# A change to a kernel

A Trainium2 kernel in raw Bass. Each change is traced through the code before it is run; then its result is given, and at the end why.

## The inputs

From the reference program:

~~~python
D_MODEL = 1024
BATCH = 1
SEQ = 512
DEPTH = 1
DEC_BATCH = 8
DEC_SEQ = 4
PAST_LEN = 2048
PAGE_SIZE = 128
LRU_WIDTH = D_MODEL // 2
LRU_BLOCKS = 8
LRU_BLOCK_W = LRU_WIDTH // LRU_BLOCKS
CONV_W = 4
RG_C = 8.0
ATTN_WIDTH = D_MODEL - LRU_WIDTH
HEAD_DIM = 64
N_HEADS = ATTN_WIDTH // HEAD_DIM
IDX_HEADS = 8
IDX_DIM = 64
TOPK_MAX = 256
QBLOCK = 128
D_FF = 4 * D_MODEL
ROPE_THETA = 10000.0
EPS = 1e-6
PROJ_SIZES = (LRU_WIDTH, LRU_WIDTH, ATTN_WIDTH, ATTN_WIDTH, ATTN_WIDTH, IDX_HEADS * IDX_DIM, IDX_DIM, IDX_HEADS)
D_IN_PROJ = sum(PROJ_SIZES)
kernel_name = 'hymba_rglru_dsa_step'
_drawn_inputs = setup_inputs
def setup_inputs(seed: int = 0) -> dict:
    key = jax.random.key(seed)
    ks = jax.random.split(key, 24)
    n_pages = PAST_LEN // PAGE_SIZE
    n_pool = (DEC_BATCH * n_pages * 5) // 4
    nrm = lambda k, shape, s: jax.random.normal(k, shape, jnp.float32) * s
    page_table = jax.random.permutation(ks[0], n_pool)[:DEC_BATCH * n_pages].reshape(DEC_BATCH, n_pages).astype(jnp.int32)
    u = jax.random.uniform(ks[1], (DEPTH, LRU_WIDTH), jnp.float32, 0.9, 0.999)
    a0 = u ** (1.0 / RG_C)
    lam = jnp.log(a0 / (1.0 - a0))
    return {
        'x_prompt': nrm(ks[2], (BATCH, SEQ, D_MODEL), 1.0),
        'x_sample': nrm(ks[3], (DEC_BATCH, DEC_SEQ, D_MODEL), 1.0),
        'cache_k': nrm(ks[4], (DEPTH, n_pool, PAGE_SIZE, N_HEADS, HEAD_DIM), 1.0),
        'cache_v': nrm(ks[5], (DEPTH, n_pool, PAGE_SIZE, N_HEADS, HEAD_DIM), 1.0),
        'cache_kidx': nrm(ks[6], (DEPTH, n_pool, PAGE_SIZE, IDX_DIM), 1.0),
        'state_h': nrm(ks[7], (DEPTH, DEC_BATCH, LRU_WIDTH), 0.5),
        'state_conv': nrm(ks[8], (DEPTH, DEC_BATCH, CONV_W - 1, LRU_WIDTH), 1.0),
        'page_table': page_table,
        'g_pre_mix': 1.0 + nrm(ks[9], (DEPTH, D_MODEL), 0.02),
        'w_in': nrm(ks[10], (DEPTH, D_MODEL, D_IN_PROJ), D_MODEL ** -0.5),
        'conv_w': nrm(ks[11], (DEPTH, CONV_W, LRU_WIDTH), CONV_W ** -0.5),
        'conv_b': nrm(ks[12], (DEPTH, LRU_WIDTH), 0.01),
        'w_a': nrm(ks[13], (DEPTH, LRU_BLOCKS, LRU_BLOCK_W, LRU_BLOCK_W), LRU_BLOCK_W ** -0.5),
        'b_a': nrm(ks[14], (DEPTH, LRU_WIDTH), 0.01),
        'w_i': nrm(ks[15], (DEPTH, LRU_BLOCKS, LRU_BLOCK_W, LRU_BLOCK_W), LRU_BLOCK_W ** -0.5),
        'b_i': nrm(ks[16], (DEPTH, LRU_WIDTH), 0.01),
        'lam': lam,
        'w_out': nrm(ks[17], (DEPTH, D_MODEL, D_MODEL), D_MODEL ** -0.5),
        'g_post_mix': 1.0 + nrm(ks[18], (DEPTH, D_MODEL), 0.02),
        'g_pre_ffn': 1.0 + nrm(ks[19], (DEPTH, D_MODEL), 0.02),
        'w_ff1': nrm(ks[20], (DEPTH, D_MODEL, D_FF), D_MODEL ** -0.5),
        'w_ff2': nrm(ks[21], (DEPTH, D_FF, D_MODEL), D_FF ** -0.5),
        'g_post_ffn': 1.0 + nrm(ks[22], (DEPTH, D_MODEL), 0.02),
    }
def setup_inputs(seed=0):
    import zlib
    import numpy as np
    out = dict(_drawn_inputs(seed))
    spreads = {}
    factors = {'b_a': 22.439, 'b_i': 8.0, 'g_post_mix': 10.704, 'g_pre_ffn': 39.181, 'g_post_ffn': 58.803}
    for name, (base, spread) in spreads.items():
        noise = np.random.default_rng([zlib.crc32(name.encode()), seed]).standard_normal(out[name].shape)
        drawn = base * np.exp(spread * noise) if base else spread * noise
        out[name] = __import__('jax').numpy.asarray(drawn.astype(out[name].dtype))
    for name, factor in factors.items():
        out[name] = (out[name] * factor).astype(out[name].dtype)
    return out
~~~

## The kernel

This version passes the check below. Parts that the changes do not touch are left out, as marked.

~~~python
from contextlib import ExitStack
import concourse.bass as bass
from concourse import mybir
P = 128
F32 = mybir.dt.float32
F32R = mybir.dt.float32r
I32 = mybir.dt.int32
ALU = mybir.AluOpType
ACT = mybir.ActivationFunctionType
AX_X = mybir.AxisListType.X
D_MODEL = 1024
SEQ = 512
# ... lines 13 to 49 left out
PIECE = KT * P
AHEAD = 3
HT = FT // 2
KH = KT // 2
BLOCK = PIECE // 2
LATE = ("S2", "S1", "S3", "S4", "A22")
SUMS = ("S2", "S4")
VALUES = ("T2", "T1", "T3", "T4", "B22")
SECOND = ("M6", "M5", "M7", "M4", "M3")
def done(name, j):
    if name in ("M1", "M2"):
        return 2 * j + (1 if name == "M1" else 2)
    return 2 * HT + 5 * j + SECOND.index(name) + 1
# ... lines 63 to 86 left out
def build(nc, xT_d, par_d, w_in_d, w_value_d, w_kw_d, w_out_d, w_mlp_d, wgate_d, ck_d, cv_d, ci_d, steps_d, pages_d,
          ident_d, rope_d, causal_d, ind_d, newmask_d, keyoff_d, yT_d, kT_d, v_d, kiT_d, lru_d):
    with ExitStack() as ctx:
        def sb(name, shape, dt=F32):
            return ctx.enter_context(nc.sbuf_tensor(name, shape, dt))
        def sem(name):
            return ctx.enter_context(nc.semaphore(name))
# ... lines 94 to 104 left out
        wring = region("wring", [P, 2, 4096])
        arena = region("arena", [P, 17872])
        scp = region("scp", [P, 1152])
# ... lines 108 to 110 left out
        hn_lo = over("hn_lo", [P, KT, NT], "regQ", 0)
        h_rest = over("h_rest", [P, 2 * FT, HALF], "arena", 0)
        value3 = over("value3", [P, 2 * KT, HALF], "regM", 0)
        value4 = over("value4", [P, KT, HALF], "lx", NT)
        raw_at = (("scp", 0), ("wring", 4096), ("wring", 4096 + PIECE), ("wring", 0))
        hi_at = (("qbd", 0), ("wring", 4096 + 2 * PIECE), ("wring", 4096 + 3 * PIECE), ("wring", PIECE))
        w_raw = [over(f"w_raw{s}", [P, PIECE], *raw_at[s], dt=F32) for s in range(4)]
        w_lo = [over(f"w_lo{s}", [P, PIECE], *raw_at[s]) for s in range(4)]
        w_hi = [over(f"w_hi{s}", [P, PIECE], *hi_at[s]) for s in range(4)]
        nh_low = over("nh_low", [P, 4, NT], "regM", 4 * NT)
        nh_high = over("nh_high", [P, 4, NT], "arena", 17864 - 4 * NT)
        nh_lo = over("nh_lo", [P, KT, NT], "regR", 0)
        x_hi = [over(f"x_hi{m}", [P, KT, P], "wring", 4096 + m * PIECE) for m in range(CT)]
        x_lo = [over(f"x_lo{m}", [P, KT, P], "wring", m * PIECE) for m in range(CT)]
        mix_lo = over("mix_lo", [P, KT, NT], "regM", 0)
        mix_low = over("mix_low", [P, CT, NT], "arena", 12960)
        mix_high = [over("mix_high0", [P, CT, HALF], "lx", NT), over("mix_high1", [P, CT, HALF], "arena", 3 * 2048)]
        wo_at = [("qbd", 0)] + [("arena", m * PIECE) for m in range(6)] + [("arena", 17864 - PIECE)]
        wo_hi = [over(f"wo_hi{m}", [P, KT, P], *wo_at[m]) for m in range(KT)]
        def mix_hi(k, hf):
            return mix_low[:, k, hf * HALF:(hf + 1) * HALF] if k < CT else mix_high[hf][:, k - CT, :]
        def wo_lo(m):
            return (x_lo if m < CT else x_hi)[m % CT]
        def nh_hi(k):
            return nh_low[:, k, :] if k < 4 else nh_high[:, k - 4, :]
        smask = over("smask", [P, ROW], "arena", 3 * 2048 + 2 * ROW)
        kwrow = sb("kwrow", [P, 5, 72])
        wgate = region("wgate", [P, 2, CT, P])
        ident = sb("ident", [P, P])
        averager = sb("averager", [P, P])
        causal = sb("causal", [P, P])
        ind = sb("ind", [P, GRP, P])
        ind_r = sb("ind_r", [P, GRP, P], F32R)
        wT = sb("wT", [NS, GRP, P])
        wm = sb("wm", [P, GRP, NS])
        newmask = sb("newmask", [P, NS])
        par = sb("par", [P, NPAR])
        keyoff = sb("keyoff", [P, 1])
# ... lines 149 to 155 stand in the diff
        s3_at = [("wring", 2 * PIECE + BLOCK), ("kw_diag", 0), ("wring", 5 * PIECE + BLOCK)]
        places = {"S2": a11_at, "S4": a12_at, "S3": s3_at, "A22": a22_at, "S1": s1_at}
        b_raw = {b: [over(f"{b}_raw{i}", [P, BLOCK], *at, dt=F32) for i, at in enumerate(ats)] for b, ats in places.items()}
        b_lo = {b: [over(f"{b}_lo{i}", [P, BLOCK], *at) for i, at in enumerate(ats)] for b, ats in places.items()}
        hi_places = {"S2": [("qbd", 0), ("wring", 6 * PIECE + BLOCK)], "S1": [("qbd", BLOCK), ("wring", 0)],
                     "S3": [("wring", 4 * PIECE), ("wring", BLOCK)], "S4": [("wring", 4 * PIECE + BLOCK), ("wring", PIECE)],
# ... lines 162 to 167 stand in the diff
        top = sb("top", [P, TOPK_S])
        least = sb("least", [P, 1])
        counts = sb("counts", [P, 2])
        counts4 = sb("counts4", [NS, CHUNKS, 2])
        room4 = sb("room4", [NS, CHUNKS])
        room = sb("room", [P, 1])
        pack = sb("pack", [P, CT, 36])
        sp = sb("sp", [P, 8 * CT])
        eps = sb("eps", [P, 1])
        root_eps = sb("root_eps", [P, 1])
        steps = sb("steps", [1, KSTEPS * 4], I32)
        stat = sb("stat", [P, 4, 4])
        sstat = sb("sstat", [P, GRP, 8])
        def tiles(region, n=KT):
            return region[:, 0:n * NT].rearrange("p (k t) -> p k t", t=NT)
        xT = tiles(regX)
        hnT = tiles(regR)
        mixT = tiles(regM)
        sqT = tiles(regQ)
        xgT = tiles(regM)
        cos_r, sin_r, rstd_in = (regQ[:, i * NT:(i + 1) * NT] for i in range(4, 7))
        oT = tiles(regR)
        fT = tiles(regM)
        qiT, qT = (regQ[:, i * CT * NT:(i + 1) * CT * NT].rearrange("p (k t) -> p k t", t=NT) for i in range(2))
        S = regX[:, 0:GRP * NKEY].rearrange("p (g c) -> p g c", g=GRP)
        R = regM[:, 0:GRP * NKEY].rearrange("p (g c) -> p g c", g=GRP)
        spare = regM[:, 0:4 * NT]
        lists = spare[0:NS, 0:CHUNKS * TOPK_S].rearrange("q (c i) -> q c i", c=CHUNKS)
        merged = [spare[0:NS, (4 + 2 * i) * TOPK_S:(6 + 2 * i) * TOPK_S] for i in range(2)]
        above, upto = spare[:, 0:ROW], spare[:, ROW:2 * ROW]
        at = 0
        def carve(n):
            nonlocal at
            at += n
            return arena[:, at - n:at]
        kv = carve(3 * 2048).rearrange("p (s b c) -> p s b c", s=3, b=4)
        k_slot = [kv[:, 2], regQ[:, 0:2048].rearrange("p (b c) -> p b c", b=4), kv[:, 0], kv[:, 1]]
        v_slot = [kv[:, 2], kv[:, 0], kv[:, 1], regX[:, 0:2048].rearrange("p (b c) -> p b c", b=4)]
# ... lines 206 to 248 left out
        w_tile = [[wring[:, s, m * PIECE:(m + 1) * PIECE].rearrange("p (k c) -> p k c", k=KT) for m in range(CT)] for s in range(2)]
        w_value = wring[:, 1, :].rearrange("p (k c) -> p k c", k=KT)
# ... lines 251 to 349 left out
        piece_in = [sem(f"piece_in{s}") for s in range(4)]
# ... lines 351 to 358 left out
        prod_mm = sem("prod_mm")
# ... lines 360 to 365 left out
        a11_in = [sem(f"a11_in{i}") for i in range(2)]
        late_in = [sem(f"late_in{i}") for i in range(2)]
        s1_base = [sem(f"s1_base{i}") for i in range(2)]
        s3_base = [sem(f"s3_base{i}") for i in range(2)]
# ... lines 370 to 377 left out
        def a_block(name, j):
            return w_mlp_d[j + (HT if name in ("A21", "A22") else 0)][:, slice(0, BLOCK) if name in ("A11", "A21") else slice(BLOCK, PIECE)]
# ... lines 380 to 388 left out
        block = ctx.enter_context(nc.Block())
        N_CONST = 8
        def load_tiles(eng, block, tiles):
            slot = TILE_SLOT[block]
            src = w_out_d[(block - OUT0) * CT:(block - OUT0 + 1) * CT] if block >= OUT0 else w_in_d[block * CT:(block + 1) * CT]
            for m in tiles:
                eng.dma_start(wring[:, slot, m * PIECE:(m + 1) * PIECE], src[m]).then_inc(w_in[slot][m], 16)
        @block.sync
        def _(eng):
# ... lines 398 to 410 left out
            eng.dma_start(wgate[:, :, :, :], wgate_d).then_inc(const_in, 16)
            load_tiles(eng, Q, range(CT))
            page_regs = [eng.alloc_register(f"page{b4}") for b4 in range(4)]
            def stream(s, slot, landed, table, freed, uses):
                eng.load(page_regs, steps[0:1, bass.ds(s * 4, 4)])
                page = [eng.snap(r, min_val=0, max_val=NPOOL - 1) for r in page_regs]
                if freed is not None:
                    eng.wait_ge(freed, uses)
                for b4 in range(4):
                    eng.dma_start(slot[:, b4, :], table[bass.ds(page[b4], 1), :, :].rearrange("a p c -> p (a c)")).then_inc(landed, 16)
            def keys(s, slot, freed, uses):
                stream(s, k_slot[slot], kv_in[slot], ck_d, freed, uses)
            def values(s, slot, freed, uses):
                stream(s, v_slot[slot], v_in[slot], cv_d, freed, uses)
            def index_keys(j):
                eng.load(page_regs, steps[0:1, j * 4:(j + 1) * 4])
                rows, cols = HD * (j // 8), P * (j % 8)
                for b4 in range(4):
                    page = eng.snap(page_regs[b4], min_val=0, max_val=NPOOL - 1)
                    eng.dma_start(kidxT[0][rows:rows + HD, b4, cols:cols + P],
                                  ci_d[bass.ds(page, 1), :, :].rearrange("a d k -> (a d) k")).then_inc(kidx_in[0], 16)
            eng.wait_ge(steps_in, 16)
            for j in range(NPG):
                index_keys(j)
            keys(0, 0, None, 0)
            eng.wait_ge(qis_rd, 1)
            keys(1, 1, pi_mm, 24)
            keys(2, 2, kd_mm, 5)
            keys(3, 3, kd_mm, 5)
            with eng.Fori(0, KSTEPS // SLOTS - 1) as i:
                for j in range(SLOTS):
                    keys(i * SLOTS + (SLOTS + j), j, k_mm, i * SLOTS + (j + 1))
            values(0, 0, k_mm, KSTEPS - 3)
            values(1, 1, k_mm, KSTEPS - 1)
            values(2, 2, k_mm, KSTEPS)
            values(3, 3, st_tr, 5)
            with eng.Fori(0, KSTEPS // SLOTS - 1) as i:
                for j in range(SLOTS):
                    values(i * SLOTS + (SLOTS + j), j, v_mm, i * SLOTS + (j + 1))
# ... lines 450 to 456 stand in the diff
            eng.wait_ge(gemm_mm, E_WO + 13)
            piece(1, 1)
            piece(2, 2)
            eng.wait_ge(gemm_mm, E_WO + 16)
            piece(3, 3)
            for n in range(4, HT):
# ... lines 463 to 469 stand in the diff
                    load("S3", 1)
            eng.wait_ge(prod_mm, done("M2", 12))
# ... lines 472 to 486 stand in the diff
                    load("S1", j + 3)
                    eng.wait_ge(prod_mm, done("M7", j))
                    load("S3", j + 3)
# ... lines 490 to 496 stand in the diff
            eng.wait_ge(prod_mm, done("M3", HT - 1))
            piece(3, FT + 3)
            for i in range(4, 2 * FT):
                eng.wait_ge(piece_mm, i - 3)
                piece(i % 4, FT + i % FT)
            for k in range(KT):
                eng.wait_ge(y_rd, KT + k + 1)
                eng.dma_start(yT_d[:, k, half_cols[1]], xT[:, k, half_cols[1]]).then_inc(stored, 16)
            eng.wait_ge(state_stored, 16 * 4)
            eng.wait_ge(ki_stored, 16)
            eng.wait_ge(first_stored, 16 * KT)
            eng.wait_ge(stored, 16 * KT)
        ci_rows = ci_d.rearrange("n d k -> (n d) k")
        @block.gpsimd
        def _(eng):
            steps = [0]
            def link(ins):
                steps[0] += 1
                ins.then_inc(pool_step, 1)
                eng.wait_ge(pool_step, steps[0])
            def gather(dst, rows, index, landed):
                eng.indirect_dma_start(dst, None, rows, bass.IndirectOffsetOnAxis(ap=index, axis=0)).then_inc(landed, 16)
            nc.gpsimd.memset(pTp_at[:, 0:512], 0.0)
            nc.gpsimd.memset(qbd[:, :, :, :], 0.0)
            nc.gpsimd.memset(xl[:, :, 0:3], 0.0).then_inc(zero_rd, 1)
            nc.gpsimd.memset(scs[0:P - NS, CHUNK:ROW], OUT_OF_REACH).then_inc(pad_rd, 1)
            eng.wait_ge(rows_rd, 1)
            def index_keys(first, last):
                for n in range(first, last):
                    b4, j = n // 8, n % 8
                    gather(kidxT[1][:, b4, j * P:(j + 1) * P], ci_rows, row_i[:, b4, j:j + 1], kidx_in[1])
            eng.wait_ge(xg_even, KT // 2)
            eng.wait_ge(sq_pair, KT // 2)
            index_keys(0, 4)
            def rope(t, out, parts=P):
                r, w = raw[0:parts, t % 2, :], swp[0:parts, t % 2, :]
                eng.wait_ge(gemm_ev, 2 * t + 2)
# ... lines 534 to 557 left out
            for m in range(CT):
                eng.dma_start(wring[:, 0, m * PIECE:(m + 1) * PIECE], w_out_d[m]).then_inc(out_in[m], 16)
# ... lines 560 to 569 left out
            def sum1(n):
                eng.wait_ge(s1_base[n % 2], 16 * (n // 2 + 1))
                eng.dma_start(b_raw["S1"][place("S1", n)][:, :], a_block("A21", n), accum_op=ALU.add).then_inc(s1_in[n % 2], 16)
            def sum3(n):
                eng.wait_ge(neg_rd, n + 1)
                eng.dma_start(b_raw["S3"][place("S3", n)][:, :], a_block("A21", n), accum_op=ALU.add).then_inc(s3_in[n % 2], 16)
# ... lines 576 to 581 left out
        @block.scalar
        def _(eng):
# ... lines 584 to 663 left out
            eng.dma_start(wring[:, 1, :], w_value_d).then_inc(w_value_in, 16)
# ... lines 665 to 675 left out
            def round_weights(block, m):
                eng.wait_ge(w_in[0][m], 16 * TILE_SLOT[:block + 1].count(0))
                if block == XL and m < 3:
                    eng.wait_ge(v_piece, m + 1)
                elif block == XL:
# ... lines 681 to 845 left out
                if u >= 2:
                    transposed_out(u - 2)
                if u in (11, 14, 17, 20):
                    round_recurrent((u - 11) // 3)
                if u == 23:
                    round_output_weights(0)
                if 29 <= u < 33:
                    round_heads(0, u - 29)
            load_tiles(eng, OUT1, range(CT))
            round_output_weights(1)
            round_output_weights(2)
            def sample_heads_out():
                for g in range(GRP):
                    eng.wait_ge(so_tr, g + 1)
                    for m in range(CT):
                        for hh in range(2):
                            h = 2 * m + hh
                            src = bank[6 + g][HD * hh:HD * hh + HD, m * P:(m + 1) * P].rearrange("p (b h t) -> p b h t", b=4, h=NH)[:, :, h, :]
                            dst = mixT[HD * hh:HD * hh + HD, 4 + m, SEQ + 16 * g:SEQ + 16 * g + 16].rearrange("p (b t) -> p b t", b=4)
                            last = nc.scalar.copy(dst, src)
                    last.then_inc(so_ev, 1)
            def mixer_out(hf, i):
                src = gemm_out(E_WO + KT * hf + i)
                m = OUT_ORDER[hf][i]
                c = half_cols[hf]
                nc.scalar.activation(oT[:, m, c], src[:, 0:HALF], ACT.Identity, scale=par[:, G_POST_MIX + m:G_POST_MIX + m + 1])
                nc.scalar.activation(sqT[:, m, c], src[:, 0:HALF], ACT.Square).then_inc(gemm_ev, 1)
            def residual_squares(hf, tiles_):
                for k in tiles_:
                    eng.wait_ge(x1_rd, hf * KT + k + 1)
                    nc.scalar.activation(sqT[:, k, half_cols[hf]], xT[:, k, half_cols[hf]], ACT.Square).then_inc(sq_rd, 1)
            def round_input(hf, tiles_):
                for k in tiles_:
                    eng.wait_ge(hn_f, hf * KT + k + 1)
                    nc.scalar.copy(hn_hi[:, k, half_cols[hf]], hn_f32[hf][:, k, :]).then_inc(hn_hi_rd, 1)
            def round_piece(n):
                eng.wait_ge(piece_in[n % 4], 16 * (n // 4 + 1))
                if n >= 4:
# ... lines 884 to 890 stand in the diff
            for m in range(KT):
                mixer_out(0, m)
                if m == 0:
                    round_output_weights(3)
                    sample_heads_out()
                    round_output_weights(4)
                if m == 1:
                    nc.scalar.activation(root_eps[:, :], eps[:, :], ACT.Sqrt)
                    round_output_weights(5)
                    round_heads(1, 0)
                    round_heads(1, 1)
                if m == 2:
                    round_output_weights(6)
                    round_heads(1, 2)
                    round_heads(1, 3)
                if m == 3:
                    round_output_weights(7)
            root_mean_square("mix0")
            mixer_out(1, 0)
            residual_squares(0, range(0, 4))
            mixer_out(1, 1)
            residual_squares(0, range(4, KT))
            mixer_out(1, 2)
            round_piece(0)
            root_mean_square("x0")
            mixer_out(1, 3)
            mixer_out(1, 4)
            round_input(0, range(0, 4))
            mixer_out(1, 5)
            round_input(0, range(4, KT))
            mixer_out(1, 6)
            round_piece(1)
            mixer_out(1, 7)
            round_piece(2)
            def keep_m1(j):
                eng.wait_ge(prod_mm, done("M1", j))
                nc.scalar.copy(m1[:, j, :], bank[2 * (j % 3)][:, 0:HALF]).then_inc(m1_rd, 1)
            def hidden(r, name, j):
                h = {"C11": h11, "C21": h21, "C22": h22, "C12": h12}[name][:, j, :]
                eng.wait_ge(c_rd, added(name, j))
                nc.scalar.activation(relu_t[:, r % 2, :], h, ACT.Relu).then_inc(mlp_ev, 1)
                eng.wait_ge(mlp_ev, r + 1)
                nc.scalar.activation(h, relu_t[:, r % 2, :], ACT.Square).then_inc(h_rd, 1)
            def late_hidden(name, j):
                hidden(HT + 3 * j + ("C21", "C22", "C12").index(name), name, j)
            def negate(n):
                eng.wait_ge(s3_base[n % 2], 16 * (n // 2 + 1))
                a = b_raw["S3"][place("S3", n)][:, :]
                nc.scalar.activation(a, a, ACT.Identity, scale=-1.0).then_inc(neg_rd, 1)
            def round_values(name, first, last):
                for k in range(first, last):
                    if name == "B22":
                        eng.wait_ge(hn_f, 2 * KT)
                    else:
                        eng.wait_ge(t_rd, 4 * k + ("T1", "T2", "T3", "T4").index(name) + 1)
                    nc.scalar.copy(value_hi(name, k), value_f32(name, k)).then_inc(hn_hi_rd, 1)
# ... lines 947 to 952 stand in the diff
                    eng.wait_ge(prod_mm, done({"S2": "M6", "S3": "M7", "S1": "M5", "A22": "M4", "S4": "M3"}[name], n - 2))
                elif n == 1:
                    eng.wait_ge(prod_mm, done("M2", 13 if name == "S2" else 15))
                else:
                    eng.wait_ge(prod_mm, done("M2", 12 if name in ("S2", "S1") else 13))
                nc.scalar.copy(b_hi[name][n % 2][:, :], b_raw[name][place(name, n)][:, :]).then_inc(w_hi_rd, 1)
            def round_hidden(half, k):
                nc.scalar.copy(h_hi(k), h_all[:, hidden_tile_at(half, k), :]).then_inc(h_hi_rd, 1)
            def output(half, m):
                c = half_cols[half]
                eng.wait_ge(piece_mm, half * FT + 4 * m + 4)
                src = bank[m % 4]
                nc.scalar.activation(sqO[:, m, :], src[:, 0:HALF], ACT.Square)
                nc.scalar.activation(fT[:, m, c], src[:, 0:HALF], ACT.Identity, scale=par[:, G_POST_FFN + m:G_POST_FFN + m + 1]).then_inc(mlp_ev, 1)
            eng.wait_ge(state_stored, 16 * 4)
            for j in range(HT):
                if j in (3, 4):
                    residual_squares(1, range(3 * j - 9, 3 * j - 6))
                if j == 5:
                    residual_squares(1, range(6, KT))
                keep_m1(j)
                if j + AHEAD < HT:
                    round_piece(j + AHEAD)
                if j == 0:
                    root_mean_square("mix1")
                if j == 7:
                    root_mean_square("x1")
                if j == 8:
                    negate(0)
                if 10 <= j < 14:
                    round_values("T2", j - 10, j - 9)
                    round_values("T1", j - 10, j - 9)
                if j == 12:
                    negate(1)
                if j == 14:
                    round_block("S2", 0)
                    round_block("S1", 0)
                    round_values("T3", 0, 2)
                if j == 15:
                    round_block("S3", 0)
                    round_values("T3", 2, KH)
                    round_block("S4", 0)
                if j >= 2:
                    hidden(j - 2, "C11", j - 2)
            round_values("T4", 0, KH)
            hidden(HT - 2, "C11", HT - 2)
            round_values("B22", 0, KH)
            hidden(HT - 1, "C11", HT - 1)
# ... lines 1001 to 1024 stand in the diff
            eng.wait_ge(prod_mm, done("M5", HT - 1))
            eng.wait_ge(h_rd, HT + 3 * (HT - 1) + 1)
            for k in range(HT, HT + KT):
                round_hidden(0, k)
            late_hidden("C22", HT - 1)
            round_last_piece(2)
            for k in range(HT + KT, FT):
                round_hidden(0, k)
            late_hidden("C12", HT - 1)
            eng.wait_ge(h_rd, HIDDEN)
            for half in range(2):
                for i in range(FT):
                    n = half * FT + i
                    if half == 1 and i == 3:
                        root_mean_square("mlp0")
                    if i % 4 == 3:
                        output(half, i // 4)
                    if n + AHEAD < 2 * FT:
                        round_last_piece(n + AHEAD)
                    if half == 0 and i >= FT - 4:
                        p = i - FT + 4
                        eng.wait_ge(piece_mm, n + 1)
                        for k in range(p * KT, (p + 1) * KT):
                            round_hidden(1, k)
            root_mean_square("mlp1")
        @block.vector
        def _(eng):
            steps = [0]
            vec = nc.vector
            def link(ins):
                steps[0] += 1
                ins.then_inc(dve_step, 1)
                eng.wait_ge(dve_step, steps[0])
            vec.memset(eps[:, :], EPS)
            vec.memset(averager[:, :], 1.0 / D_MODEL).then_inc(averager_rd, 1)
            eng.wait_ge(par_in, 16)
            for k in range(1, KT, 2):
# ... lines 1062 to 1119 left out
            for u in range(24):
                n, h = u // NH + 1, u % NH
                nk = P * (n + 1)
                acc = scp[:, SCP_AT[n]:SCP_AT[n] + nk]
# ... lines 1124 to 1131 left out
            for n in range(1, QB):
                last = scp[:, SCP_AT[n] + n * P:SCP_AT[n] + (n + 1) * P]
                link(vec.tensor_tensor(last, last, causal[:, :], ALU.add))
            link(vec.tensor_copy(work_p, scp[:, :]))
# ... lines 1136 to 1143 left out
            link(vec.tensor_tensor(work_p, work_p, scp[:, :], ALU.not_equal))
            vec.tensor_scalar(scp[:, :], work_p, -OUT_OF_REACH, OUT_OF_REACH, ALU.mult, ALU.add).then_inc(pmask_rd, 1)
# ... lines 1146 to 1303 left out
            def masked(u):
                n, h = u // NH, u % NH
                nk = P * (n + 1)
                mask = causal[:, :] if n == 0 else scp[:, SCP_AT[n]:SCP_AT[n] + nk]
# ... lines 1308 to 1339 left out
                    pair_out((u - 6) // 2)
                if u in (13, 16, 19, 22):
                    rest_of_recurrent((u - 13) // 3)
                if u == 25:
                    rest_of_output_weights(0)
                if 32 <= u < 36:
                    rest_of_heads(0, u - 32)
            sample_out(1)
            for m in range(1, KT):
                rest_of_output_weights(m)
                if m >= CT:
                    rest_of_heads(1, m - CT)
            eng.wait_ge(x_again, 16)
            def rest_of_piece(n):
                eng.wait_ge(w_hi_rd, n + 1)
                vec.tensor_tensor(w_lo[n % 4][:, :], w_raw[n % 4][:, :], w_hi[n % 4][:, :].bitcast(F32), ALU.subtract).then_inc(w_lo_rd, 1)
            def rest_of_input(hf, k):
                c = half_cols[hf]
                eng.wait_ge(hn_hi_rd, hf * KT + k + 1)
                vec.tensor_tensor(hn_lo[:, k, c], hn_f32[hf][:, k, :], hn_hi[:, k, c].bitcast(F32), ALU.subtract).then_inc(hn_lo_rd, 1)
            def values(k):
                b11, b21 = (hn_f32[0][:, i + k, :] for i in (0, KH))
                b12, b22 = (hn_f32[1][:, i + k, :] for i in (0, KH))
                eng.wait_ge(hn_f, KT + 2 * k + 2)
                vec.tensor_tensor(b11, b12, b11, ALU.subtract).then_inc(t_rd, 1)
                eng.wait_ge(t_rd, 4 * k + 1)
                vec.tensor_tensor(t2[:, k, :], b22, b11, ALU.subtract).then_inc(t_rd, 1)
                vec.tensor_tensor(b12, b12, b22, ALU.subtract).then_inc(t_rd, 1)
                eng.wait_ge(t_rd, 4 * k + 2)
                vec.tensor_tensor(b21, b21, t2[:, k, :], ALU.subtract).then_inc(t_rd, 1)
            def rest_of_values(name, first=0, last=KH):
                for k in range(first, last):
                    eng.wait_ge(hn_hi_rd, split_value(name, k))
                    vec.tensor_tensor(value_lo(name, k), value_f32(name, k), value_hi(name, k).bitcast(F32), ALU.subtract).then_inc(hn_lo_rd, 1)
            def weights(name, n):
                return b_raw[name][place(name, n)][:, :]
            def s2(n):
                eng.wait_ge(a11_in[n % 2], 16 * (n // 2 + 1))
# ... lines 1378 to 1384 stand in the diff
                eng.wait_ge(w_hi_rd, split_block(name, n))
                vec.tensor_tensor(b_lo[name][place(name, n)][:, :], weights(name, n), b_hi[name][n % 2][:, :].bitcast(F32),
                                  ALU.subtract).then_inc(w_lo_rd, 1)
            def add(name, j):
                bank_of, dst, src = {"C11": ("M2", h11, m1), "U1": ("M6", h12, m1), "U2": ("M7", h22, h12), "T": ("M5", h12, h12),
                                     "C21": ("M4", h21, h22), "C22": ("M5", h22, h22), "C12": ("M3", h12, h12)}[name]
                eng.wait_ge(prod_mm, done(bank_of, j))
                if name == "C11":
                    eng.wait_ge(m1_rd, j + 1)
                else:
                    before = {"U1": ("C11", HT - 1), "U2": ("U1", j), "T": ("U1", j), "C21": ("U2", j), "C22": ("U2", j), "C12": ("T", j)}[name]
                    eng.wait_ge(c_rd, added(*before))
                b = bank[2 * (j % 3) + 1 if name == "C11" else late_bank(bank_of, j)]
                vec.tensor_tensor(dst[:, j, :], b[:, 0:HALF], src[:, j, :], ALU.add).then_inc(c_rd, 1)
            def sum_of_squares(hf, landed, counts, first=1, last=KT, order=OUT_ORDER[0]):
                c, total = half_cols[hf], order[0]
                for k in range(first, last):
                    eng.wait_ge(landed, counts + k + 1)
                    ins = vec.tensor_tensor(sqT[:, total, c], sqT[:, total, c], sqT[:, order[k], c], ALU.add)
                    if k < KT - 1:
                        link(ins)
                if last == KT:
                    ins.then_inc(sum_rd, 1)
            def sum_of_output(half, k):
                eng.wait_ge(mlp_ev, HIDDEN + half * KT + k + 1)
                ins = vec.tensor_tensor(sqO[:, 0, :], sqO[:, 0, :], sqO[:, k, :], ALU.add)
                if k < KT - 1:
                    link(ins)
                else:
                    ins.then_inc(sum_rd, 1)
            def mark(ins):
                steps[0] += 1
                ins.then_inc(dve_step, 1)
                return steps[0]
            def residuals_and_squares(hf):
                c = half_cols[hf]
                total = sqT[:, 0, c]
                for k in range(KT + 3):
# ... lines 1423 to 1460 left out
            def rest_of_last_piece(i):
                eng.wait_ge(w_hi_rd, SPLIT + i + 1)
                vec.tensor_tensor(w_lo[i % 4][:, :], w_raw[i % 4][:, :], w_hi[i % 4][:, :].bitcast(F32), ALU.subtract).then_inc(w_lo_rd, 1)
# ... lines 1464 to 1482 left out
            for j in range(HT):
# ... lines 1484 to 1499 left out
                    s2(0)
                    s4(0)
                if j == 7:
                    inverse_rms("x1")
                if 7 <= j < 11:
                    normalized_input(1, j - 7)
                    normalized_input(1, KH + j - 7)
                    values(j - 7)
                if j + AHEAD < HT:
                    rest_of_piece(j + AHEAD)
                if 9 <= j < 13:
                    rest_of_values("T2", j - 9, j - 8)
                    rest_of_values("T1", j - 9, j - 8)
                if j == 13:
                    rest_of_block("S2", 0)
                    rest_of_block("S1", 0)
                    rest_of_values("T3", 0, 2)
                if j == 14:
                    rest_of_block("S3", 0)
                    rest_of_values("T3", 2, KH)
                    rest_of_block("S4", 0)
                if j == 15:
                    rest_of_values("T4")
            add("C11", HT - 1)
            for j in range(HT):
                n = j + 1
                if j >= 1:
                    add("C21", j - 1)
                    add("C22", j - 1)
                if n < HT:
                    s2(n)
                if j >= 1:
                    add("C12", j - 1)
                else:
                    rest_of_values("B22")
                if n < HT:
                    s4(n)
                rest_of_block("A22", j)
# ... lines 1538 to 1551 stand in the diff
            add("C22", HT - 1)
            for k in range(HT, HT + KT):
                rest_of_hidden(0, k)
            add("C12", HT - 1)
            rest_of_last_piece(2)
            for k in range(HT + KT, FT):
                rest_of_hidden(0, k)
            for half in range(2):
                for i in range(FT):
                    n = half * FT + i
                    if half == 1:
                        if i == 5:
                            inverse_rms("mlp0")
                        if 6 <= i < 14:
                            final(0, i - 6)
                    if i % 4 == 3 and i > 3:
                        sum_of_output(half, i // 4)
                    if n + AHEAD < 2 * FT:
                        rest_of_last_piece(n + AHEAD)
                    if half == 0 and i >= FT - 4:
                        p = i - FT + 4
                        for k in range(p * KT, (p + 1) * KT):
                            rest_of_hidden(1, k)
            inverse_rms("mlp1")
            last_results()
        @block.tensor
        def _(eng):
            pe = nc.tensor
            def mean_square(norm, squares, k, first=0):
                for b, c in zip(NORMS[NORM[norm]][1], half_cols):
                    if b is not None:
                        ins = pe.matmul(bank[b][:, 0:HALF], averager[:, :], squares[:, k, c], start=(k == first), stop=(k == KT - 1))
                if k == KT - 1:
                    ins.then_inc(ssq_mm, 1)
            def slot_free(e):
                if e >= 4:
                    eng.wait_ge(gemm_ev, e - 3)
            def product(e, hf, lhs, rhs, parts=P, ready=None, middle=None):
# ... lines 1590 to 1601 left out
            def weights(block, m):
                slot = TILE_SLOT[block]
                if block == OUT0:
                    eng.wait_ge(out_in[m], 16)
                    return w_tile[slot][m]
                eng.wait_ge(w_in[slot][m], 16 * TILE_SLOT[:block + 1].count(slot))
# ... lines 1608 to 1641 left out
            for u in range(0, 24, 2):
# ... lines 1643 to 1646 left out
                elif u == 2:
# ... lines 1648 to 1681 left out
            def key_scores(s):
# ... lines 1683 to 1686 left out
                elif s == 0:
# ... lines 1688 to 1694 left out
            def lru_gate(c, u):
# ... lines 1696 to 1703 left out
                pe.matmul(bank[6 + n % 2][:, 0:HALF], wgate[:, u // 2, c, :], xcs[c % 2][:, hf * HALF:(hf + 1) * HALF],
                          start=True, stop=True).then_inc(lg_mm, 1)
            def half_product(block, e, hf, m, middle=None):
                w = weights(block, m)
# ... lines 1708 to 1716 left out
            def value_tile(i):
                j, e = V_ORDER[i], E_V + i
                slot_free(e)
                for k in range(KT):
# ... lines 1721 to 1726 left out
                    if j < 4 and k % 2 == 1:
                        if k == KT - 1:
                            ins.then_inc(gemm_mm, 1)
                        elif i == 4:
# ... lines 1731 to 1747 left out
            def sample_mask(n):
# ... lines 1749 to 1753 left out
                elif n >= 2:
# ... lines 1755 to 1758 left out
            def sample_transposes(n):
# ... lines 1760 to 1764 left out
                elif n == 5:
                    eng.wait_ge(sm_ev, 10)
                elif n > 5:
                    eng.wait_ge(st_ev, n)
                elif n >= 2:
# ... lines 1770 to 1807 left out
            def split_half(block, first_e, m, hf, middle=None):
                p, e = (block - XL) * CT + m, first_e + 2 * m + hf
# ... lines 1810 to 1887 left out
            def att_transposes(u):
# ... lines 1889 to 1892 left out
                elif u == 0:
# ... lines 1894 to 1909 left out
            for u in range(ATT_UNITS + 5):
# ... lines 1911 to 1918 left out
                elif u % 3 == 1 and MID_VALUES + 1 + u // 3 < KSTEPS:
# ... lines 1920 to 1941 left out
            def mixer_product(e, hf, m, opening):
# ... lines 1943 to 1945 left out
                for k in range(KT):
                    if opening and (hf, k) == (0, 0):
                        eng.wait_ge(mix_lo_rd, CT)
                    elif opening and k >= CT:
# ... lines 1950 to 1973 left out
            def product(b, lhs_hi, lhs_lo, rhs_hi, rhs_lo, ready=None):
# ... lines 1975 to 1980 left out
                ins.then_inc(prod_mm, 1)
            def first_product(second, j):
                s, c = j % 4, half_cols[0]
                cols = slice(BLOCK * second, BLOCK * second + BLOCK)
# ... lines 1985 to 1993 left out
            def late_product(name, j):
                block, value = {"M6": ("S2", "T2"), "M5": ("S1", "T1"), "M7": ("S3", "T3"), "M4": ("A22", "T4"), "M3": ("S4", "B22")}[name]
                eng.wait_ge(w_lo_rd, split_block(block, j))
# ... lines 1997 to 2004 left out
                product(late_bank(name, j), b_hi[block][j % 2][:, :], b_lo[block][place(block, j)][:, :], lambda k: value_hi(value, k),
# ... lines 2006 to 2022 left out
            for j in range(HT):
                late_product("M6", j)
                late_product("M5", j)
# ... lines 2026 to 2039 left out
def kernel(x_prompt, x_sample, cache_k, cache_v, cache_kidx, state_h, state_conv, page_table, g_pre_mix, w_in, conv_w,
# ... lines 2041 to 2063 left out
    w2 = a["w2"][0].reshape(4, KT, P, KT, P).transpose(3, 0, 2, 1, 4).reshape(FT, P, PIECE)
    w_mlp = np.concatenate([w1, w2], axis=0)
    w_kw = wi[:, 3072:3144].reshape(KT, P, 72).transpose(1, 0, 2)
    wgate = np.zeros((P, 2, CT, P), f4)
    for n, w in enumerate((a["w_a"][0], a["w_i"][0])):
        for j in range(8):
            o = HD * (j % 2)
            wgate[o:o + HD, n, j // 2, o:o + HD] = w[j]
# ... lines 2072 to 2088 left out
    arrays = {
        "xT": xT, "par": par, "w_in": w_in_tiles, "w_value": blocks(part["v"], 512)[0], "w_kw": w_kw, "w_out": blocks(a["w_out"][0], P),
        "w_mlp": w_mlp, "wgate": wgate,
# ... lines 2092 to 2113 left out
~~~

## The check

Each version is built for the chip and then run in the instruction-level simulator with its race detector on. The run must end, and the outputs must be finite and agree with the reference within bounds. A version can fail by a data race, a semaphore race, a deadlock, NaN or inf, wrong values, a read of memory that it has not written, or a refusal by the build. The simulator fills memory that was never written with NaN and refuses most reads of bytes that still belong to an earlier tile.

## Change 1, to the kernel above

~~~diff
--- before.py
+++ after.py
@@ -149,7 +149,7 @@
         pages = sb("pages", [P, 4, NPG // 2], I32)
         row_i = sb("row_i", [P, 4, NPG // 2], I32)
         kw_diag = region("kw_diag", [P, KT * 72])
-        a11_at = [("wring", 3 * PIECE), ("scp", 0)]
+        a11_at = [("wring", 3 * PIECE), ("scp", 0), ("wgate", BLOCK)]
         a12_at = [("wgate", 0), ("scp", BLOCK), ("wring", 7 * PIECE)]
         a22_at = [("wring", 3 * PIECE + BLOCK), ("wring", 7 * PIECE + BLOCK)]
         s1_at = [("wring", 2 * PIECE), ("wgate", BLOCK), ("wring", 5 * PIECE)]
@@ -162,6 +162,8 @@
                      "A22": [("wring", 6 * PIECE), ("wring", PIECE + BLOCK)]}
         b_hi = {b: [over(f"{b}_hi{i}", [P, BLOCK], *at) for i, at in enumerate(ats)] for b, ats in hi_places.items()}
         def place(name, n):
+            if name == "S2":
+                return 2 if n == HT - 1 else n % 2
             return n % len(places[name])
         wkw = kw_diag[:, :].rearrange("p (k c) -> p k c", k=KT)
         m8 = sb("m8", [P, 3, 8])
@@ -450,7 +452,7 @@
             def piece(s, n):
                 eng.dma_start(w_raw[s][:, :], w_mlp_d[n]).then_inc(piece_in[s], 16)
             def load(name, n):
-                block, landed = {"S2": ("A11", a11_in), "S4": ("A12", late_in), "A22": ("A22", late_in), "S1": ("A22", s1_base), "S3": ("A11", s3_base)}[name]
+                block, landed = {"S2": ("A11", a11_in), "S4": ("A12", late_in), "A22": ("A22", piece_in[2:]), "S1": ("A22", s1_base), "S3": ("A11", s3_base)}[name]
                 eng.dma_start(b_raw[name][place(name, n)][:, :], a_block(block, n)).then_inc(landed[n % 2], 16)
             eng.wait_ge(pa_m, ATT_UNITS)
             piece(0, 0)
@@ -463,7 +465,7 @@
                 eng.wait_ge(prod_mm, done("M2", n - 4))
                 piece(n % 4, n)
                 if n == 4:
-                    for name in ("S1", "S3", "S2", "S4", "A22"):
+                    for name in ("S1", "S3", "S2", "S4"):
                         load(name, 0)
                 if n == 6:
                     load("S1", 1)
@@ -472,15 +474,19 @@
             load("S2", 1)
             load("S4", 1)
             eng.wait_ge(prod_mm, done("M2", 14))
-            load("A22", 1)
+            load("A22", 0)
             eng.wait_ge(w_sum_rd, summed("S2", 0))
             load("S1", 2)
             load("S3", 2)
-            for j in range(HT):
+            for j in range(HT - 2):
                 eng.wait_ge(prod_mm, done("M6", j))
+                if j == 0:
+                    load("A22", 1)
                 if j + 2 < HT:
+                    load("S4", j + 2)
+                    if j + 2 == HT - 1:
+                        eng.wait_ge(prod_mm, done("M5", j))
                     load("S2", j + 2)
-                    load("S4", j + 2)
                 if j + 3 < HT:
                     eng.wait_ge(w_sum_rd, summed("S2", j + 1))
                     eng.wait_ge(prod_mm, done("M5", j))
@@ -490,7 +496,9 @@
                 if j + 2 < HT:
                     eng.wait_ge(prod_mm, done("M4", j))
                     load("A22", j + 2)
+            eng.wait_ge(prod_mm, done("M5", HT - 2))
             piece(0, FT)
+            eng.wait_ge(prod_mm, done("M6", HT - 1))
             piece(1, FT + 1)
             eng.wait_ge(prod_mm, done("M4", HT - 1))
             piece(2, FT + 2)
@@ -884,7 +892,7 @@
                     eng.wait_ge(prod_mm, done("M2", n - 4))
                 nc.scalar.copy(w_hi[n % 4][:, :], w_raw[n % 4][:, :]).then_inc(w_hi_rd, 1)
             def round_last_piece(i):
-                eng.wait_ge(piece_in[i % 4], 16 * (4 + i // 4 + 1))
+                eng.wait_ge(piece_in[i % 4], 16 * ((HT // 4 if i % 4 < 2 else HT // 4 + HT // 2) + i // 4 + 1))
                 if i >= 4:
                     eng.wait_ge(piece_mm, i - 3)
                 nc.scalar.copy(w_hi[i % 4][:, :], w_raw[i % 4][:, :]).then_inc(w_hi_rd, 1)
@@ -947,6 +955,8 @@
             def round_block(name, n):
                 if name == "S3":
                     eng.wait_ge(s3_in[n % 2], 16 * (n // 2 + 1))
+                elif name == "A22":
+                    eng.wait_ge(piece_in[2 + n % 2], 16 * (HT // 4 + n // 2 + 1))
                 else:
                     eng.wait_ge(w_sum_rd, summed("S2" if name in ("S1", "S2") else "S4", n))
                 if n >= 2:
@@ -1001,24 +1011,25 @@
             for j in range(HT):
                 n = j + 1
                 round_block("A22", j)
+                if n == HT:
+                    round_last_piece(0)
                 if j >= 1:
                     late_hidden("C21", j - 1)
                 if n < HT:
                     round_block("S2", n)
+                    round_block("S1", n)
                 if j + 2 < HT:
                     negate(j + 2)
                 if j >= 1:
                     late_hidden("C22", j - 1)
                 if n < HT:
-                    round_block("S1", n)
+                    round_block("S3", n)
+                else:
+                    round_last_piece(1)
                 if j >= 1:
                     late_hidden("C12", j - 1)
                 if n < HT:
-                    round_block("S3", n)
                     round_block("S4", n)
-                else:
-                    round_last_piece(0)
-                    round_last_piece(1)
                 eng.wait_ge(h_rd, j + 1)
                 round_hidden(0, j)
             late_hidden("C21", HT - 1)
@@ -1378,7 +1389,7 @@
                 eng.wait_ge(s1_in[n % 2], 16 * (n // 2 + 1))
                 vec.tensor_tensor(weights("S2", n), weights("S1", n), weights("S2", n), ALU.subtract).then_inc(w_sum_rd, 1)
             def s4(n):
-                eng.wait_ge(late_in[n % 2], 32 * (n // 2 + 1))
+                eng.wait_ge(late_in[n % 2], 16 * (n // 2 + 1))
                 eng.wait_ge(w_sum_rd, summed("S2", n))
                 vec.tensor_tensor(weights("S4", n), weights("S4", n), weights("S2", n), ALU.subtract).then_inc(w_sum_rd, 1)
             def rest_of_block(name, n):
@@ -1538,14 +1549,15 @@
                 if n < HT:
                     rest_of_block("S2", n)
                     rest_of_block("S1", n)
-                    rest_of_block("S3", n)
+                else:
+                    rest_of_last_piece(0)
                 add("U1", j)
                 if n < HT:
+                    rest_of_block("S3", n)
                     rest_of_block("S4", n)
                 add("U2", j)
                 add("T", j)
                 if n == HT:
-                    rest_of_last_piece(0)
                     rest_of_last_piece(1)
                 rest_of_hidden(0, j)
             add("C21", HT - 1)
~~~

### Trace

1. The hunks in order.
 - `a11_at` gains ("wgate", BLOCK), so S2 has three raw/lo places.
 - `place("S2", n)` returns 2 for n = 15, else n % 2.
 - A22 loads increment `piece_in[2:]` instead of `late_in`.
 - A22(0) moves from the n == 4 group to after M2(14). A22(1) moves to after M6(0).
 - The sync loop runs j = 0..13. S4(j+2) is issued before S2(j+2), and at j = 13 an M5(13) wait comes before S2(15).
 - `piece(0, FT)` waits for M5(14), `piece(1, FT+1)` for M6(15).
 - `round_last_piece` gets new thresholds.
 - `round_block("A22")` waits on `piece_in`.
 - The scalar loop moves S1 and S3 and the last pieces 0 and 1 earlier.
 - `s4` waits for 16 per use instead of 32.
 - The vector loop moves S3 behind U1 and last piece 0 ahead of it.

2. Numbers: KT = 8, PIECE = 1024, BLOCK = 512, FT = 32, HT = 16. `done` in the second phase gives M6(j) = 33+5j, M5 = 34+5j, M7 = 35+5j, M4 = 36+5j, M3 = 37+5j. The region `wgate` holds 2·4·128 = 1024 floats, so the view [512, 1024) fits. No storage is added.

3. Does S2(15) in wgate[512:1024] meet another tenant? `s1_at[1]` is the same range, used by S1(n) with n % 3 = 1, last at n = 13. S1(15) is at place 0, wring 2·PIECE. The readers of S1(13) are `s2(13)`, the scalar copy, the vector remainder and M5(13). M5(13) waits for the remainder's `w_lo_rd`, which follows the others. `eng.wait_ge(prod_mm, done("M5", j))` at j = 13 waits for 99, and S2(15) is issued after it. S4(15) takes wgate[0:512], its predecessor S4(12) was read by M3(12) = 97, and its load waits for M6(13) = 98. The two halves are disjoint.

4. Does every user of S2 name the new place? The load, `weights`, `rest_of_block`, `round_block` and `late_product` all index with `place(...)`. `b_raw` and `b_lo` are built from all of `a11_at`. `s4(15)` reads `weights("S2", 15)`, hence the same bytes, before `rest_of_block("S2", 15)` overwrites them with the low part.

5. S2 and S4 loads at a middle trip, j = 6: M6(6) = 63. S4(8) takes place 2, last used by S4(5), whose M3(5) = 62. S2(8) takes place 0, last used by S2(6), read by M6(6) and by `s4(6)`. `s4(6)` precedes `rest_of_block("S2", 6)` on the vector queue, whose increment M6(6) waited for. Swapping the two issues loses no wait.

6. Counts on `piece_in[2]`: pieces 2, 6, 10, 14 give 64. A22(0) brings 80 and `round_block("A22", 0)` waits for 16·(4+0+1) = 80. A22(14) brings 16·12 = 192 and its wait is 16·(4+7+1) = 192. Last piece 2 waits for 16·(12+0+1) = 208. `piece_in[3]` matches with A22(1) to A22(15). For slots 0 and 1 the first last-piece wait is 16·(4+0+1) = 80, as no A22 goes there.

7. Can two DMAs be in flight on one of these semaphores? The Trainium skill warns that partial increments of two DMAs can fill one count. A22(0) is issued after M2(14), whose operand came from a scalar copy that waited for piece 14. A22(1) follows M6(0), later than piece 15's use. A22(n+2) follows M4(n). Piece FT+2 follows M4(15) and FT+3 follows M3(15). Each increment is behind the preceding wait.

8. `late_in` now has S4 only. `s4(0)` waits for 16 on `late_in[0]`; S4(2) comes after M6(0), which needs the vector's `rest_of_block("S2", 0)`, queued behind `s4(0)`. `s4(15)` waits for 16·8 = 128 on `late_in[1]`, and eight odd loads supply it. No printed line still expects 32.

9. A22 destinations: place 0 is wring 3·PIECE+BLOCK, formerly filled at n == 4, so a later fill meets fewer readers. Place 1 is wring 7·PIECE+BLOCK, inside `w_hi2`, last read for piece 14; M6(0) follows it. The hi writes of A22(0) and A22(1) keep their M2(13) and M2(15) waits. The dropped `w_sum_rd` wait for A22 had covered its landing, which `piece_in` now covers.

10. Piece FT into `w_raw0` = scp[0:1024]: tenants are S2(13), read by M6(13) = 98, and S4(13), M3(13) = 102. S2(15) is no longer there. The wait is M5(14) = 104. Its hi goes to qbd[0:1024], tenants S2 hi(14), M6(14) = 103, and S1 hi(14), M5(14) = 104. The scalar copy follows the DMA, hence 104. This closes exactly at the limit.

11. Piece FT+1 into wring 4·PIECE: S3 hi(14), M7(14) = 105, and S4 hi(14), M3(14) = 107. The wait is M6(15) = 108. Its hi at 6·PIECE: A22 hi(14), M4(14) = 106, and S2 hi(15), M6(15) = 108. Closed. Piece FT+2 lands on S1(14) and S3(14), hi on S4(14) and A22(15), behind M4(15) = 111.

12. Did the orders behind `split_block` change? Scalar still rounds A22(j), S2, S1, S3, S4(n), and finally A22(15), last 0, last 1. Vector keeps that order for `w_lo_rd`. The `add` and `late_hidden` sequences keep their internal orders, so `c_rd`, `h_rd` and `mlp_ev` indices hold.

13. Is there a cycle in the scalar moves? At j, `round_block("S1", n)` comes before `negate(j+2)`; it waits for `summed("S2", n)`, which the S2 round just before it already met, and M5(j-1), whose inputs were rounded earlier. S3(n) needs `s3_in` behind `negate(n)`, run at j-1. The vector's S3(n) behind `add("U1", j)` needs M6(j), whose S2(j) split is one trip older.

14. End of the loop, j = 15: scalar's last piece 0 needs only M5(14), whose S1(14) split was finished at trip 13. Vector's C21(14), C22(14), C12(14) precede its last piece 0 and do not need it. Scalar's last piece 1 needs M6(15), split at trip 14; vector's last piece 0 does not wait for piece 1. S2(15) delayed to M5(13) also holds no one: `s2(15)` stands behind `add("C22", 13)`.

15. The bank-free waits inside `late_product`, the placement of the `h_hi` tiles and gpsimd's sum order are left out. The printed vector add order is unchanged. The riskiest new access is the S2(15) DMA into wgate[512:1024], closed by `eng.wait_ge(prod_mm, done("M5", j))`; next comes the scalar write of qbd for last piece 0, closed by the M5(14) wait. No fault was found, and the forecast is that the version passes.

Verdict before the run: it passes the check (chance of passing: 88 in 100).

### Result

The version passed the check. It also gave the right result on a Trainium2 chip.

## Why change 1 passed

A near version failed with a semaphore race:

~~~text
SemaphoreRace: SP (I-1229) increments semaphore 219:piece_in0 from 64 to 80 and is not ordered after Activation (I-2769)'s wait for it >= 64, which can be met by SP (I-1222) (incremented it to 64) and also by this update: on hardware the wait may pass after either.
~~~

From that version to this one:

~~~diff
--- before.py
+++ after.py
@@ -453,5 +453,5 @@
                 eng.dma_start(w_raw[s][:, :], w_mlp_d[n]).then_inc(piece_in[s], 16)
             def load(name, n):
-                block, landed = {"S2": ("A11", a11_in), "S4": ("A12", late_in), "A22": ("A22", piece_in), "S1": ("A22", s1_base), "S3": ("A11", s3_base)}[name]
+                block, landed = {"S2": ("A11", a11_in), "S4": ("A12", late_in), "A22": ("A22", piece_in[2:]), "S1": ("A22", s1_base), "S3": ("A11", s3_base)}[name]
                 eng.dma_start(b_raw[name][place(name, n)][:, :], a_block(block, n)).then_inc(landed[n % 2], 16)
             eng.wait_ge(pa_m, ATT_UNITS)
@@ -471,10 +471,9 @@
                     load("S1", 1)
                     load("S3", 1)
-            load("A22", 0)
             eng.wait_ge(prod_mm, done("M2", 12))
             load("S2", 1)
             load("S4", 1)
             eng.wait_ge(prod_mm, done("M2", 14))
-            load("A22", 1)
+            load("A22", 0)
             eng.wait_ge(w_sum_rd, summed("S2", 0))
             load("S1", 2)
@@ -482,4 +481,6 @@
             for j in range(HT - 2):
                 eng.wait_ge(prod_mm, done("M6", j))
+                if j == 0:
+                    load("A22", 1)
                 if j + 2 < HT:
                     load("S4", j + 2)
@@ -892,5 +893,5 @@
                 nc.scalar.copy(w_hi[n % 4][:, :], w_raw[n % 4][:, :]).then_inc(w_hi_rd, 1)
             def round_last_piece(i):
-                eng.wait_ge(piece_in[i % 4], 16 * ((HT // 4 if i % 4 >= 2 else HT // 4 + HT // 2) + i // 4 + 1))
+                eng.wait_ge(piece_in[i % 4], 16 * ((HT // 4 if i % 4 < 2 else HT // 4 + HT // 2) + i // 4 + 1))
                 if i >= 4:
                     eng.wait_ge(piece_mm, i - 3)
@@ -956,5 +957,5 @@
                     eng.wait_ge(s3_in[n % 2], 16 * (n // 2 + 1))
                 elif name == "A22":
-                    eng.wait_ge(piece_in[n % 2], 16 * (HT // 4 + n // 2 + 1))
+                    eng.wait_ge(piece_in[2 + n % 2], 16 * (HT // 4 + n // 2 + 1))
                 else:
                     eng.wait_ge(w_sum_rd, summed("S2" if name in ("S1", "S2") else "S4", n))
~~~

The easiest place to break was `piece_in`, which now counts both the weight pieces and A22. In the near version `load("A22", 0)` stood right after the piece loop and incremented `piece_in[0]`. The last wait ahead of it was `eng.wait_ge(prod_mm, done("M2", n - 4))` at n = 15, so M2(11). Piece 12 was still unproven. Its wait is `round_piece(12)`, 16·(12//4+1) = 64, likely Activation I-2769. Likely I-1222 is the load of piece 12, and I-1229 is A22(0), taking 64 to 80. The rule behind the message: an update that a wait did not count but that can meet it is a race when it is ordered neither after that wait nor after the increments that the wait counted. The DMA page adds that increments of two transfers in flight can fill one count.

The passing version uses `piece_in[2:]`. A22(0) now stands behind `eng.wait_ge(prod_mm, done("M2", 14))`. M2(14) used piece 14, the last one on `piece_in[2]`, so the wait for 64 is past. A22(1) on `piece_in[3]` is issued inside the loop behind `eng.wait_ge(prod_mm, done("M6", j))` at j = 0. M6(0) = 33 follows both M2(15) and the scalar `round_piece(15)`. The thresholds move along: A22 first waits for 80, and last pieces 0 and 2 wait for 80 and 208.

The trace in hindsight. The forecast was right. Step 7 decided it: it asked whether two transfers could be in flight on one `piece_in` semaphore and closed A22(0) with M2(14) and A22(1) with M6(0). Step 6's counts recount correctly: 80, 192 and 208. So do the limits in steps 10 and 11: 104, 108 and 111. Step 12 leans on `split_block`, whose body is left out, and step 15 names the bank waits, `h_hi` places and gpsimd order as unseen. The pass settles these for the simulator, and the chip run gave the right result.

To carry over. When a DMA stream is moved onto a semaphore that already counts another stream, check for the first new increment that the issuing queue is already ordered behind the last old wait on that same semaphore, or behind the increments which that wait counted. Then recount every later threshold.
